# A change to a kernel

A Trainium2 kernel in raw Bass. Each change is traced through the code before it is run; then its result is given, and at the end why.

## The inputs

From the reference program:

~~~python
D_MODEL = 1024
BATCH = 1
SEQ = 2048
DEPTH = 1
DEC_BATCH = 8
DEC_SEQ = 4
PAST_LEN = 2048
PAGE_SIZE = 128
HEAD_DIM = 64
ATT_WIDTH = D_MODEL // 2
ATT_HEADS = ATT_WIDTH // HEAD_DIM
SSM_WIDTH = D_MODEL - ATT_WIDTH
SSM_CH = 16
SSM_GROUPS = SSM_WIDTH // SSM_CH
SSM_STATE = 64
DILATIONS = ((128, 1), (512, 4), (2048, 16))
MAX_SPAN = max(w for w, _ in DILATIONS)
Q_BLOCK = 128
FFN_HIDDEN = -(-8 * D_MODEL // (3 * 256)) * 256
N_MOD = 6
EPS = 1e-6
kernel_name = 'hymba_s5_longnet_decode_step'
~~~

The reference program's inputs, by name, type and shape:

~~~text
x_prompt: float32 [1, 2048, 1024]
x_sample: float32 [8, 4, 1024]
cache_k: float32 [1, 8, 2048, 8, 64]
cache_v: float32 [1, 8, 2048, 8, 64]
state_ssm_re: float32 [1, 8, 32, 64]
state_ssm_im: float32 [1, 8, 32, 64]
c_prompt: float32 [1, 1024]
c_sample: float32 [8, 1024]
norm1_g: float32 [1, 1024]
norm2_g: float32 [1, 1024]
w_ada: float32 [1, 1024, 6144]
b_ada: float32 [1, 6144]
w_in: float32 [1, 1024, 2048]
q_gain: float32 [1, 64]
k_gain: float32 [1, 64]
ssm_a_re: float32 [1, 32, 64]
ssm_a_im: float32 [1, 32, 64]
ssm_log_dt: float32 [1, 32]
ssm_b_re: float32 [1, 32, 64, 16]
ssm_b_im: float32 [1, 32, 64, 16]
ssm_c_re: float32 [1, 32, 16, 64]
ssm_c_im: float32 [1, 32, 16, 64]
ssm_d: float32 [1, 512]
w_glu: float32 [1, 512, 512]
attn_out_g: float32 [1, 512]
ssm_out_g: float32 [1, 512]
w_out: float32 [1, 1024, 1024]
w_gate: float32 [1, 1024, 2816]
w_up: float32 [1, 1024, 2816]
w_down: float32 [1, 2816, 1024]
~~~

## The kernel

This version passes the check below. Parts that the changes do not touch are left out, as marked.

~~~python
import concourse.bass as bass
from concourse import mybir
from contextlib import ExitStack
import math
F32 = mybir.dt.float32
F32R = mybir.dt.float32r
ALU = mybir.AluOpType
ACT = mybir.ActivationFunctionType
AX = mybir.AxisListType
D = 1024
SEQ = 2048
NB, TS = 8, 4
NS = NB * TS
# ... lines 14 to 19 left out
FF = 2816
# ... lines 21 to 23 left out
class Steps:
    def __init__(self, eng, sem, base=0):
        self.eng, self.sem, self.base, self.n = eng, sem, base, 0
# ... lines 27 to 29 left out
    def wait(self):
        self.eng.wait_ge(self.sem, self.base + self.n)
# ... lines 32 to 34 left out
class Pool_:
# ... lines 36 to 38 left out
    def sb(self, name, shape, dt=F32):
        return self.ctx.enter_context(self.nc.sbuf_tensor(name + self.suffix, shape, dt))
    def ps(self, name, shape):
        return self.ctx.enter_context(self.nc.psum_tensor(name + self.suffix, shape, F32))
    def sem(self, name):
        handle = self.ctx.enter_context(self.nc.semaphore(name + self.suffix))
        self.nums.append(handle.num)
        return handle
# ... lines 47 to 62 left out
    def __init__(self, add, i=None, mult=0):
        self.add, self.i, self.mult = add, i, mult
# ... lines 65 to 90 left out
def wait(eng, sem, value):
    if not isinstance(value, int) or value > 0:
        eng.wait_ge(sem, value)
# ... lines 94 to 113 left out
def attention_stage(nc, t, const):
# ... lines 115 to 167 left out
    with ExitStack() as ctx:
        P = Pool_(nc, ctx)
# ... lines 170 to 188 left out
        (turned, out_act, out_dve, scored, masked, exped, valued, oT_sb, oT_back, o_sb) = (
            P.sem("a_" + x) for x in ("turned", "outa", "outd", "sc", "mk", "ex", "pv", "ots", "otb", "ob"))
        block = ctx.enter_context(nc.Block())
        def wait_turned(eng, u):
            eng.wait_ge(turned, turn_index[u] + 1)
        def wait_out(eng, u):
            eng.wait_ge((out_dve, out_act)[by_act(u)], out_count[u])
        def turn_bank(u):
            return t_ps[turn_index[u] % 2]
        def turned_out(eng, move, u):
            wait_turned(eng, u)
# ... lines 200 to 206 left out
            else:
                i, x = u
                if i >= 2:
                    eng.wait_ge(valued, i - 1)
# ... lines 211 to 247 left out
        def _(pe):
            ident = const["ident"]
# ... lines 250 to 253 left out
            def turn_rows(u):
# ... lines 255 to 260 left out
                mm.then_inc(turned, 1)
# ... lines 262 to 276 left out
            def probs(i):
                n, quad = divmod(i, 2)
                pe.wait_ge(exped, i + 1)
                for u in units(i):
# ... lines 281 to 285 left out
                    mm.then_inc(turned, 1)
# ... lines 287 to 326 left out
        def _(act):
# ... lines 328 to 337 left out
            def oT_out(n):
# ... lines 339 to 341 left out
                act.activation(oT[:, n % 2].rearrange("p j n -> p (j n)"), o_ps[n % 2][:, :], ACT.Copy).then_inc(oT_sb, 1)
# ... lines 343 to 405 left out
def front_stage(nc, t, const, keep):
# ... lines 407 to 422 left out
    with ExitStack() as ctx:
        P = Pool_(nc, ctx)
# ... lines 425 to 465 left out
        ident, eps, sgn, nsgn = (const[v] for v in ("ident", "eps", "sgn", "nsgn"))
# ... lines 467 to 487 left out
        def load_mod_bias(eng, r):
            for c in range(4):
                n = r * W2 + c * 512
                eng.dma_start(mod[32 * c:32 * c + NC, :], b_ada_v[:, n:n + 512].broadcast_to([NC, 512])).then_inc(d_ba if r else d_ba0, 16)
        def store_mod(eng, r):
            for c in range(4):
                n = r * W2 + c * 512
                eng.dma_start(t["mod"][:, n:n + 512], mod[32 * c:32 * c + NC, :]).then_inc(d_mst, 16)
        def load_octet(eng, o):
            gs = slice(o * OCT, (o + 1) * OCT)
            for dst, (top, bottom) in ((bA, ("ssm_b_re", "ssm_b_im")), (bJ, ("ssm_b_im", "ssm_b_re"))):
                for part, name in enumerate((top, bottom)):
                    eng.dma_start(dst[part * ST:(part + 1) * ST], t[name][gs].rearrange("g n c -> n g c")).then_inc(d_oct, 16)
            for j, name in enumerate(("ssm_c_re", "ssm_c_im", "ssm_c_im", "ssm_c_re")):
                eng.dma_start(cin[:, j, :], t[name][gs].rearrange("g c n -> (g c) n")).then_inc(d_oct, 16)
        @block.sync
        def _(sp):
# ... lines 505 to 524 left out
            for n in range(T):
# ... lines 526 to 556 left out
                if n == LAST - 2:
# ... lines 558 to 560 left out
                    sp.dma_start(h[0:NS, :], t["norm1_g"].rearrange("(o n) -> o n", o=1).broadcast_to([NS, D])).then_inc(d_sg, 16)
# ... lines 562 to 584 left out
        def _(act):
# ... lines 586 to 614 left out
            def turned(n):
# ... lines 616 to 621 left out
                act.activation(hT[:, n % 2, 0, :, 0:r], hT_ps[:, :].rearrange("p (k n) -> p k n", n=128)[:, :, 0:r], ACT.Copy).then_inc(hT_hi, 1)
            def rounded(k):
                act.wait_ge(d_win[k], 16)
                act.wait_ge(s_mm, 1)
                act.activation(w[1][k][:, :], w_raw[0][k][:, :], ACT.Copy).then_inc(w_hi, 1)
            norm(0)
            act.wait_ge(spread, 1)
            act.activation(B[:, :], out_ps[:, 0:D], ACT.Copy).then_inc(s_B, 1)
# ... lines 630 to 639 left out
            for n in range(T):
# ... lines 641 to 651 left out
                if 1 <= n <= UNITS:
                    act.wait_ge(s_wt, n)
                    act.wait_ge(d_zw, 16 * (n - 1))
                    act.activation(wT[:, :, :, :].rearrange("p a g c -> p (a g c)"), psY[:, :], ACT.Copy).then_inc(s_wTo, 1)
# ... lines 656 to 658 left out
                act.activation(vu[0:r, 0:AW], out_ps[0:r, D:D + AW], ACT.Copy).then_inc(v_out, 1)
# ... lines 660 to 662 left out
                act.activation(vu[0:r, AW:D], out_ps[0:r, D + AW:2 * D], ACT.Copy).then_inc(u_out, 1)
        @block.tensor
        def _(pe):
# ... lines 666 to 715 left out
            def product(n, c, k):
# ... lines 717 to 722 left out
            def turn_w(u):
# ... lines 724 to 730 left out
                for a, v in enumerate((wA, wJ)):
                    for g in range(UG):
                        mm = pe.transpose(psY[:, (a * UG + g) * 128:(a * UG + g + 1) * 128], v[:, g].rearrange("p s c -> p (s c)"), ident[:, :])
# ... lines 734 to 755 left out
            for k in range(KT):
                pe.wait_ge(w_lo, k + 1)
                for c in range(4):
                    product(0, c, k)
                if k == 5:
                    turn(1)
            for n in range(1, T):
                pe.wait_ge(hT_lo, n + 1)
                for c in range(4):
                    pe.wait_ge((qk_normed, qk_normed, v_out, u_out)[c], n)
                    for k in range(KT):
                        product(n, c, k)
                    between(n, c)
        @block.vector
        def _(dve):
# ... lines 771 to 843 left out
            def ahead(n):
# ... lines 845 to 859 left out
            def octet(o, ps):
# ... lines 861 to 878 left out
                dve.tensor_scalar(cA[:, :, :].rearrange("p g c -> p (g c)"), ps[:, 0:128], sgn[:, :], None, ALU.mult)
                dve.tensor_scalar(cJ[:, :, :].rearrange("p g c -> p (g c)"), ps[:, 128:256], -1.0, None, ALU.mult).then_inc(s_small, 1)
                dve.wait_ge(s_small, o + 1)
            def unit(u):
# ... lines 883 to 908 left out
            def toeplitz_out(u):
# ... lines 910 to 914 left out
                for g in range(UG):
                    last = dve.scalar_tensor_tensor(m_sb[:, j + g, 0:CH], ident[0:CH, 0:CH], dT[:, u * UG + g:u * UG + g + 1],
# ... lines 917 to 925 left out
            ahead(0)
# ... lines 927 to 930 left out
            ahead(1)
            for k in range(6, KT):
                rest(k)
            for n in range(T):
# ... lines 935 to 937 left out
                if n + 1 == LAST:
                    dve.wait_ge(d_sA, 32)
                    dve.wait_ge(d_sg, 16)
                    dve.scalar_tensor_tensor(A[0:NS, :], A[0:NS, :], 1.0, h[0:NS, :], ALU.add, ALU.mult).then_inc(scaled, 1)
                    dve.wait_ge(scaled, 2)
                if 1 < n + 1 < T:
                    ahead(n + 1)
                dve.wait_ge(qk_sq, n + 1)
                dve.tensor_reduce(hss[0:r, 0, :], qk[0:r, :].rearrange("p (a d) -> p a d", d=HD), AX.X, ALU.add).then_inc(qk_ss, 1)
# ... lines 947 to 958 left out
                if n < UNITS:
                    unit(n)
# ... lines 961 to 1042 left out
def state_space_stage(nc, t, const, keep):
    UT = 4
    AHEAD_T, AHEAD_V = 3, 2
    WIDE = NCH + NB
    with ExitStack() as ctx:
        P = Pool_(nc, ctx)
# ... lines 1049 to 1067 left out
        ps_t = [P.ps(f"y_ps_t{x}", [128, 512]) for x in range(2)]
        ps_v = [[P.ps(f"y_ps_v{x}{a}", [128, 512]) for a in range(2)] for x in range(2)]
        ps_y = [P.ps(f"y_ps_y{x}", [128, 512]) for x in range(2)]
        d_w, d_t, d_m = (P.sem2("y_" + x) for x in ("dw", "dt", "dm"))
        d_u = [P.sem(f"y_du{x}") for x in range(BLKS)]
        (d_us, d_h, d_y, d_f, zeroed, grouped, trp, uTs, v_ps, gmul, gsub, hl_made, scanned, turned, fin_made, yp, ya, hinp, h0s, h0t, has, hlp, finp, tails) = (
# ... lines 1074 to 1084 left out
        def tables(g):
            b, j = divmod(g, GB)
            return zc[:, b % 2, Z_T:Z_COLS].rearrange("p (a g k) -> p a g k", a=2, g=GB)[:, :, j, :]
        def part(g, at):
            b, j = divmod(g, GB)
            return zc[:, b % 2, at + j * 128:at + (j + 1) * 128]
        @block.sync
        def _(sp):
# ... lines 1093 to 1095 left out
            def load_zc(b):
                for c0, c1, sem in ((Z_W, Z_M, d_w), (Z_T, Z_COLS, d_t), (Z_M, Z_T, d_m)):
                    sp.dma_start(zc[:, b % 2, c0:c1], t["zc"][b, :, c0:c1]).then_inc(sem[b % 2], 16)
# ... lines 1099 to 1125 left out
        def _(pool):
            pool.memset(uSg[:, :, 0:TS, :], 0.0)
            pool.memset(H[:, :, :, 0:1], 0.0).then_inc(zeroed, 1)
            for g in range(GROUPS):
# ... lines 1130 to 1136 left out
                pool.tensor_tensor(H[:, q, 1, 1:], tabs[:, 1, :], G[:, q, :], ALU.mult).then_inc(turned, 1)
# ... lines 1138 to 1140 left out
        def _(act):
            def turned_in(g):
# ... lines 1143 to 1145 left out
                act.activation(uT[:, g % UT, :], ps_t[g % 2][:, 0:WIDE], ACT.Copy).then_inc(uTs, 1)
            def group(b):
# ... lines 1148 to 1150 left out
                if b == 0:
                    act.wait_ge(d_us, 16)
                    act.activation(uSg[:, :, TS:, :].rearrange("p g s c -> p s g c"), uS[:, :, :].rearrange("p s (g c) -> p s g c", g=GROUPS), ACT.Copy)
                for h in range(HALF):
                    last = act.activation(ug[:, b % 2, h].rearrange("p g s c -> p s g c"), u[:, b % 2, h].rearrange("p s (g c) -> p s g c", g=GB), ACT.Copy)
# ... lines 1156 to 1159 left out
            for g in range(GROUPS):
# ... lines 1161 to 1165 left out
                ps = ps_y[g % 2]
                act.activation(y[:, :, :, channels(g)], ps[:, 0:256].rearrange("p (h s c) -> p h s c", h=HALF, s=LC), ACT.Gelu_apprx_tanh)
                act.activation(yS[:, :, channels(g)], ps[0:NB, 256:256 + TS * CH].rearrange("p (s c) -> p s c", s=TS),
                               ACT.Gelu_apprx_tanh).then_inc(ya, 1)
        @block.tensor
        def _(pe):
            ident = const["ident"]
            def transposes(g):
# ... lines 1174 to 1179 left out
                for h in range(HALF):
                    pe.transpose(bank[:, h * 128:(h + 1) * 128], ug[:, g // GB % 2, h, g % GB].rearrange("p s c -> p (s c)"), ident[:, :])
                pe.transpose(bank[:, NCH:WIDE], uSg[:, g].rearrange("p s c -> p (s c)"), ident[0:NB, 0:NB]).then_inc(trp, 1)
# ... lines 1183 to 1192 left out
            def outputs(g):
                ps, r = ps_y[g % 2], g % UT
# ... lines 1195 to 1201 left out
                pe.matmul(ps[0:NB, 256:256 + TS * CH], uT[:, r, NCH:WIDE], m[:, TS * CH:], start=True, stop=False)
                pe.matmul(ps[0:NB, 256:256 + TS * CH], h0[:, 0, g, :], c[:, 0:TS * CH], start=False, stop=True)
                pe.wait_ge(turned, g + 1)
                for h in range(HALF):
                    o, at = ps[:, h * 128:(h + 1) * 128], slice(h * 128, (h + 1) * 128)
# ... lines 1207 to 1210 left out
            for g in range(AHEAD_T):
                transposes(g)
                if g == 0:
                    pe.wait_ge(d_h, 64)
                    for a in range(2):
                        for r in range(2):
                            mm = pe.transpose(ps_y[0][:, a * 256 + r * 128:a * 256 + (r + 1) * 128],
                                              hin[:, r, 2 * a:2 * a + 2, :].rearrange("p a n -> p (a n)"), ident[:, :])
# ... lines 1219 to 1221 left out
            for g in range(GROUPS):
# ... lines 1223 to 1226 left out
                if g == GROUPS - 1:
                    pe.wait_ge(uTs, GROUPS)
                    pe.wait_ge(hl_made, GROUPS)
                    for r in range(2):
                        mm = pe.transpose(ps_t[0][:, r * 128:(r + 1) * 128], hl[:, r * 4:(r + 1) * 4, :].rearrange("p b g -> p (b g)"), ident[:, :])
# ... lines 1232 to 1234 left out
            pe.matmul(ps_t[1][0:GROUPS, 0:128], fin[:, 0, :], ident[:, :], start=True, stop=False)
# ... lines 1236 to 1273 left out
    name, new, dst, dstn, sem = (("cache_k", "k_new", "kt", "kn", "d_k"), ("cache_v", "v_new", "vt", "vn", "d_v"))[which]
    slot = slots[n % S_RING]
    dst, dstn, sem, seq = slot[dst], slot[dstn], slot[sem], t[name][n]
# ... lines 1277 to 1281 left out
def sample_attention_stage(nc, t, const):
# ... lines 1283 to 1289 left out
    with ExitStack() as ctx:
        P = Pool_(nc, ctx)
        slots = const["sample"] + sample_slots(nc, P, range(S_HELD, S_RING))
        kt, vt, kn, vn, d_k, d_v = ([slot[x] for slot in slots] for x in ("kt", "vt", "kn", "vn", "d_k", "d_v"))
        qs = P.sb("b_q", [NS, AW])
# ... lines 1295 to 1303 left out
        ps_t = [P.ps(f"b_ps_t{x}", [128, 512]) for x in range(3)]
        ps_s = [P.ps(f"b_ps_s{x}", [128, 512]) for x in range(3)]
        ps_p = P.ps("b_ps_p", [128, 512])
        ps_o = P.ps("b_ps_o", [128, 512])
# ... lines 1308 to 1312 left out
        def turned_out(eng, i):
            n, g = divmod(i, GT)
            if g in BY_ACT:
                eng.wait_ge(kTa, n * len(BY_ACT) + BY_ACT.index(g) + 1)
            else:
                eng.wait_ge(kTd, n * len(BY_DVE) + BY_DVE.index(g) + 1)
# ... lines 1319 to 1366 left out
        def _(pe):
            ident = const["ident"]
            rows8 = ident[:, :].rearrange("p (j i) -> p j i", i=32)[:, :, 0:ROWS8]
            def transposes(n):
                p = n % S_RING
                pe.wait_ge(d_k[p], 64 * (n // S_RING + 1))
                for g in range(GT):
# ... lines 1374 to 1378 left out
                    for j in range(PAIRS):
                        cols = slice(j * 128, (j + 1) * 128)
                        if g < S_TILES:
                            mm = pe.transpose(ps_t[i % 3][:, cols], kt[p][:, g, cols], ident[:, :])
                        else:
                            mm = pe.transpose(ps_t[i % 3][:, j * S_NEW:(j + 1) * S_NEW], kn[p][:, cols], ident[0:S_NEW, 0:S_NEW])
                    mm.then_inc(kTp, 1)
            def scores(n):
# ... lines 1387 to 1390 left out
                for b, (c0, c1) in enumerate(BANKS):
                    for j in range(PAIRS):
                        mm = pe.matmul(ps_s[b][32 * j:32 * j + 32, 0:c1 - c0], qz[:, n, j, :], kT[:, j, c0:c1], start=True, stop=True)
# ... lines 1394 to 1417 left out
            for j in range(PAIRS):
                mm = pe.transpose(ps_t[0][:, j * NS:(j + 1) * NS], qs[:, j * 128:(j + 1) * 128], ident[0:NS, 0:NS])
# ... lines 1420 to 1430 left out
        def _(act):
            def keys_out(n, gs):
                for g in gs:
# ... lines 1434 to 1437 left out
                    act.activation(keys_dst(g), keys_src(i), ACT.Copy).then_inc(kTa, 1)
            keys_out(0, BY_ACT)
            for n in range(NB):
# ... lines 1441 to 1450 left out
                act.activation(outs[:, n, :], ps_o[:, 0:128], ACT.Copy, scale=rden[:, :]).then_inc(omd, 1)
        @block.vector
        def _(dve):
# ... lines 1454 to 1462 left out
            for e in range(2):
                half = slice(e * HD, (e + 1) * HD)
                last = dve.tensor_copy(qz[half, :, :, e:ROWS8:2].rearrange("p n j t -> p j n t"),
                                       ps_t[0][half, 0:PAIRS * NS].rearrange("p (j n t) -> p j n t", j=PAIRS, n=NB))
# ... lines 1467 to 1469 left out
            for n in range(NB):
# ... lines 1471 to 1475 left out
                for b, (c0, c1) in enumerate(BANKS):
                    mx = dve.tensor_tensor_reduce(pr[:, c0:c1], ps_s[b][:, 0:c1 - c0], mask[:, c0:c1], 1.0, -3e38, ALU.add, ALU.max,
# ... lines 1478 to 1480 left out
                dve.tensor_reduce(top[:, :], tops[:, :], AX.X, ALU.max).then_inc(s_top, 1)
# ... lines 1482 to 1494 left out
RAW_C = 4
def mix_stage(nc, t, const):
    TILES = SEQ // 128 + 1
    LAST = TILES - 1
# ... lines 1499 to 1501 left out
    with ExitStack() as ctx:
        P = Pool_(nc, ctx)
        w_out = P.sb("c_wout", [128, 2, KT, D], F32R)
        w_glu = P.sb("c_wglu", [128, 2, KS, SW], F32R)
        raw = P.sb("c_raw", [128, RAW_C, D])
# ... lines 1507 to 1526 left out
        ps_yT = P.ps("c_ps_yT", [128, 512])
        ps_glu = P.ps("c_ps_glu", [128, 512])
        ps_mT = P.ps("c_ps_mT", [128, D])
        ps_w = P.ps("c_ps_w", [128, D])
        ps_h = P.ps("c_ps_h", [128, D])
        d_raw = [P.sem(f"c_draw{i}") for i in range(RAW_C)]
        d_gain, d_mod = P.sem("c_dgain"), P.sem("c_dmod")
        d_ot, d_x, d_1, d_h = P.sem2("c_dot"), P.sem2("c_dx"), P.sem2("c_d1"), const["h2_stored"]
# ... lines 1535 to 1540 left out
        def rows(n):
            return NS if n == LAST else 128
# ... lines 1543 to 1548 left out
        def piece(i):
            return raw[:, i % RAW_C, :]
# ... lines 1551 to 1555 left out
        def _(sp):
            def load_piece(i):
                if i >= RAW_C:
                    sp.wait_ge(w_lo, i - RAW_C + 1)
                if i < G_PIECES:
                    sp.dma_start(piece(i).rearrange("p (k n) -> p k n", k=2),
                                 t["w_glu"].rearrange("(k p) n -> p k n", p=128)[:, 2 * i:2 * i + 2, :]).then_inc(d_raw[i % RAW_C], 16)
                else:
                    k = i - G_PIECES
                    sp.dma_start(piece(i), t["w_out"][k * 128:(k + 1) * 128, :]).then_inc(d_raw[i % RAW_C], 16)
            def load_y(n):
                sp.dma_start(y[0:rows(n), n % 4, :], t["y"][at(n), :]).then_inc(d_y[n % 4], 16)
            def load_ot(n):
                if n == LAST:
                    sp.dma_start(ot[0:NS, n % 2, 0, 0:AW], t["att_new"]).then_inc(d_ot[n % 2], 16)
# ... lines 1571 to 1590 left out
            for which, dst in ((2, gate1), (4, A2), (3, B2)):
                load_modulation(sp, t, dst[:, 0], which, d_mod, False)
                load_modulation(sp, t, dst[0:NS, 1], which, d_mod, True)
# ... lines 1594 to 1597 left out
            for n in range(TILES):
                if n + 4 < TILES:
                    sp.wait_ge(ymd, n + 1)
                    load_y(n + 4)
                if n + 3 < TILES:
# ... lines 1603 to 1606 left out
                if 1 <= n and n + 1 < TILES:
# ... lines 1608 to 1611 left out
            for p in range(2):
                sp.wait_ge(d_1[p], 16 * ((TILES + 1 - p) // 2))
        @block.gpsimd
        def _(pool):
            for n in range(TILES):
# ... lines 1617 to 1619 left out
            for p in range(2):
                pool.wait_ge(d_h[p], 16 * ((TILES + 1 - p) // 2))
        @block.tensor
        def _(pe):
            ident = const["ident"]
            def turn_y(n):
# ... lines 1626 to 1629 left out
                for k in range(KS):
                    mm = pe.transpose(ps_yT[:, k * 128:k * 128 + r], y[0:r, n % 4, k * 128:(k + 1) * 128], ident[0:r, 0:r])
# ... lines 1632 to 1643 left out
            def turn_m(n):
# ... lines 1645 to 1648 left out
                for k in range(KT):
                    mm = pe.transpose(ps_mT[:, k * 128:k * 128 + r], m[0:r, k * 128:(k + 1) * 128], ident[0:r, 0:r])
# ... lines 1651 to 1667 left out
            def turn_h(n):
# ... lines 1669 to 1672 left out
                for k in range(KT):
                    mm = pe.transpose(ps_h[:, k * 128:k * 128 + r], h2[0:r, n % 2, k * 128:(k + 1) * 128], ident[0:r, 0:r])
                mm.then_inc(h_turned, 1)
            for n in range(-3, TILES + 1):
                for f, i in ((project, n), (turn_h, n - 1), (turn_m, n + 1), (gates, n + 2), (turn_y, n + 3)):
                    if 0 <= i < TILES:
                        f(i)
        @block.scalar
        def _(act):
            def weights(i):
                act.wait_ge(d_raw[i % RAW_C], 16 * (i // RAW_C + 1))
                if i < G_PIECES:
                    act.activation(piece_dst(i, 0), piece(i), ACT.Copy).then_inc(w_hi, 1)
                else:
# ... lines 1687 to 1689 left out
                    act.activation(piece_dst(i, 0), piece(i), ACT.Copy, scale=gain[:, k:k + 1]).then_inc(w_hi, 1)
            def y_out(n):
# ... lines 1692 to 1695 left out
                act.activation(yT[:, 0, :, 0:r], by_k(ps_yT, r), ACT.Copy).then_inc(yT_hi, 1)
# ... lines 1697 to 1718 left out
            def part_roots(n):
                r = rows(n)
                act.wait_ge(squares, 2 * n + 2)
                act.activation(ss[0:r, n % 2, 1, 0:2], ss[0:r, n % 2, 0, 0:2], ACT.Sqrt, scale=1.0 / AW, bias=const["eps"][0:r, :]).then_inc(roots, 1)
            def x1_roots(n):
                r = rows(n)
                act.wait_ge(x1_square, n + 1)
                act.activation(ss[0:r, n % 2, 1, 2:3], ss[0:r, n % 2, 0, 2:3], ACT.Sqrt, scale=1.0 / D, bias=const["eps"][0:r, :]).then_inc(x1_root, 1)
            def merge(n):
# ... lines 1728 to 1731 left out
                act.activation(m[0:r, 0:AW], oa[0:r, n % 2, :], ACT.Copy, scale=ss[0:r, n % 2, 2, 0:1]).then_inc(md, 1)
                act.activation(m[0:r, AW:], ym[0:r, :], ACT.Copy, scale=ss[0:r, n % 2, 2, 1:2]).then_inc(md, 1)
            def h_out(n):
# ... lines 1735 to 1738 left out
                act.activation(h2T[:, n % 2, 0, :, 0:r], by_k(ps_h, r), ACT.Copy).then_inc(hT_hi, 1)
            def m_out(n):
# ... lines 1741 to 1744 left out
                act.activation(mT[:, 0, :, 0:r], by_k(ps_mT, r), ACT.Copy).then_inc(mT_hi, 1)
            for i in range(G_PIECES):
                weights(i)
            for n in range(-3, TILES + 1):
                for f, i in ((gate_of, n + 1), (weigh, n + 2), (x1_squares, n - 1), (part_squares, n + 1), (x1_roots, n - 1), (part_roots, n + 1),
                             (merge, n + 1), (h_out, n - 1), (m_out, n + 1), (y_out, n + 3)):
                    if 0 <= i < TILES:
# ... lines 1752 to 1759 left out
        def _(dve):
# ... lines 1761 to 1780 left out
            def combine(n):
                if n >= 2:
                    dve.wait_ge(md, 2 * n - 2)
                if n == LAST:
                    dve.tensor_copy(oa[0:NS, n % 2, :], ot[0:NS, n % 2, 0, 0:AW]).then_inc(merged, 1)
# ... lines 1786 to 1843 left out
            for n in range(-3, TILES + 1):
                for f, i in ((gated, n + 1), (combine, n + 2), (x1_inverse, n - 1), (part_inverse, n + 1), (normed, n - 1), (residual, n), (h_rest, n - 1),
                             (m_rest, n + 1), (y_rest, n + 3), (gaps, n + 3)):
                    if n == 0 and f is residual:
                        dve.wait_ge(d_mod, 16 * 7)
                        for j, r in ((0, 128), (1, NS)):
# ... lines 1850 to 1852 left out
                    if 0 <= i < TILES:
# ... lines 1854 to 1859 left out
                        weights(i)
FB = 4
FCUTS = (((0, 512),), ((0, 512),), ((0, 512),), ((0, 272), (272, 544)))
FW = (512, 512, 512, 544)
HC = FF // 128
UP_PIECES = 2 * HC
HALF_PIECES = HC // 2
PIECES = UP_PIECES + 2 * HALF_PIECES
RAW, SPLIT = 4, 4
def ffn_stage(nc, t, const):
    UBASE = [HC * sum(len(c) for c in FCUTS[:b]) for b in range(FB + 1)]
    TILES = [[(j * 128, 128) for j in range(4)] + ([(416, NS)] if FW[b] > 512 else []) for b in range(FB)]
    TBASE = [2 * sum(len(x) for x in TILES[:b]) for b in range(FB + 1)]
    def units(b):
        return [(n, c, UBASE[b] + n * len(FCUTS[b]) + c) for n in range(HC) for c in range(len(FCUTS[b]))]
    def up_bank(b, u, j):
        return 4 * (b % 2) + 2 * (u % 2) + j
    def down_bank(b, h, j):
# ... lines 1878 to 1884 stand in the diff
    def bank_free(b, h, j):
        bank = down_bank(b, h, j)
        if h == 1:
            for i in range(len(TILES[b])):
                if down_bank(b, 0, i) == bank:
                    return None, tile_at(b, 0, i) + 1
            return UBASE[b + 1], None
        if j == 4:
            return UBASE[b + 1], None
# ... lines 1894 to 1899 stand in the diff
            eng.wait_ge((gated, upped)[i % 2], UBASE[b] + (i // 2 + 1) * len(FCUTS[b]))
        else:
            h, q = divmod(i - UP_PIECES, HALF_PIECES)
            if q < HALF_PIECES - 1:
                eng.wait_ge(w_used, (2 * b + h) * (HALF_PIECES - 1) + q + 1)
            else:
                eng.wait_ge(down, TBASE[b] + (h + 1) * len(TILES[b]))
    with ExitStack() as ctx:
        P = Pool_(nc, ctx, "_f")
        h2 = P.sb("f_h2", [128, 2, KT, 544], F32R)
        aT = P.sb("f_aT", [128, 2, HC, 544], F32R)
        raw = P.sb("f_raw", [128, RAW, 1024])
        ws = P.sb("f_ws", [128, SPLIT, 2, 1024], F32R)
        gate2 = P.sb("f_gate2", [128, 2, D])
# ... lines 1914 to 1925 stand in the diff
        @block.sync
        def _(sp):
            def load_h(b):
                if b:
                    sp.wait_ge(upped, UBASE[b])
                for k in range(KT):
                    sp.dma_start(h2[:, :, k, 0:FW[b]].bitcast(F32), t["h2T"][:, :, k, b * 512:b * 512 + FW[b]]).then_inc(d_h[k], 16)
            load_h(0)
            for b in range(FB):
                for i in range(PIECES):
# ... lines 1936 to 1941 stand in the diff
                        dst = raw[:, p % RAW, :].rearrange("p (k n) -> p k n", k=KT)
                    else:
                        h, q = divmod(i - UP_PIECES, HALF_PIECES)
                        src = t["w_down"].rearrange("(k p) n -> p k n", p=128)[:, 2 * q:2 * q + 2, h * 512:(h + 1) * 512]
                        dst = raw[:, p % RAW, :].rearrange("p (k n) -> p k n", k=2)
                    sp.dma_start(dst, src).then_inc(d_raw[p % RAW], 16)
                    if b == 0 and i == RAW - 1:
                        for j in range(2):
                            rows = (slice(0, 128), slice(96, 128))[j]
                            load_modulation(sp, t, gate2[rows, j], 5, d_g, j == 1)
                    if i == UP_PIECES + 6 and b < FB - 1:
                        load_h(b + 1)
        @block.gpsimd
        def _(pool):
            moves = [(src, new, out, s) for src, new, out in (("cache_k", "k_new", "k_sample"), ("cache_v", "v_new", "v_sample")) for s in range(NB)]
            def move(i):
                src, new, out, s = moves[i]
                pool.dma_start(t[out][s, 0:PAST - TS, :], t[src][s, TS:PAST, :]).then_inc(d_m, 16)
                pool.dma_start(t[out][s, PAST - TS:PAST, :], t[new][s * TS:(s + 1) * TS, :]).then_inc(d_m, 16)
            def load_x(b, h):
                cols = slice(h * 512, (h + 1) * 512)
                before = 16 * (b * 2 + h + (1 if b == FB - 1 and h else 0))
# ... lines 1964 to 1967 left out
                if b == FB - 1:
                    pool.dma_start(yb[96:128, 4, :], t["x1"][SEQ:ROWS, cols]).then_inc(d_x, 16)
            for b in range(FB):
                load_x(b, 0)
                for i in range(4):
                    pool.wait_ge(product, UBASE[b] + (2 + 5 * i) * len(FCUTS[b]))
                    move(4 * b + i)
                for h in range(2):
                    if h:
                        load_x(b, 1)
                    halves = 2 * b + h + 1
                    pool.wait_ge(d_x, 16 * (halves + max(0, halves - 2 * FB + 2)))
                    for j, (_, r) in enumerate(TILES[b]):
                        n = tile_at(b, h, j)
                        rows = slice(0, 128) if r == 128 else slice(96, 128)
                        pool.wait_ge(turned, n + 1)
                        if r < 128:
                            pool.wait_ge(added, n)
                        pool.tensor_tensor(yb[rows, j, :], yb[rows, j, :], tmp[rows, n % 2, :], ALU.add).then_inc(added, 1)
                    cols = slice(h * 512, (h + 1) * 512)
                    pool.wait_ge(added, tile_at(b, h, len(TILES[b]) - 1) + 1)
                    pool.dma_start(t["y_prompt"][b * 512:b * 512 + 512, cols].rearrange("(j p) n -> p j n", p=128), yb[:, 0:4, :]).then_inc(d_y, 16)
                    if b == FB - 1:
                        pool.dma_start(t["y_sample"][:, cols], yb[96:128, 4, :]).then_inc(d_y, 16)
            pool.wait_ge(d_m, 16 * 4 * NB)
# ... lines 1993 to 1998 stand in the diff
                    c0, c1 = FCUTS[b][c]
                    if u - UBASE[b] >= 2:
                        pe.wait_ge(product, u - 1)
                    elif b:
                        pe.wait_ge(turned, tile_at(b - 1, 0, 3) + 1)
                    for j in range(2):
                        p = b * PIECES + 2 * n + j
                        if c == 0:
                            pe.wait_ge(w_lo, p + 1)
                        out = ps[up_bank(b, u, j)][:, 0:c1 - c0]
                        for k in range(KT):
                            if u == UBASE[b] and j == 0:
                                pe.wait_ge(d_h[k], 16 * (b + 1))
                            for x, (a, y) in enumerate(((0, 0), (0, 1), (1, 0))):
                                mm = pe.matmul(out, ws[:, p % SPLIT, a, k * 128:(k + 1) * 128], h2[:, y, k, c0:c1],
                                               start=(k == 0 and x == 0), stop=(k == KT - 1 and x == 2))
                        mm.then_inc((gated, upped)[j], 1)
                for h in range(2):
                    for q in range(HALF_PIECES):
                        p = b * PIECES + UP_PIECES + h * HALF_PIECES + q
                        pe.wait_ge(w_lo, p + 1)
                        for k in (2 * q, 2 * q + 1):
# ... lines 2021 to 2032 stand in the diff
                                                   start=(k == 0 and x == 0), stop=(k == HC - 1 and x == 2))
                                if k == HC - 1:
# ... lines 2035 to 2040 stand in the diff
                act.wait_ge(d_raw[p % RAW], 16 * (p // RAW + 1))
# ... lines 2042 to 2047 stand in the diff
                    for p in range(SPLIT):
                        rounded(p)
                for n, c, u in units(b):
                    c0, c1 = FCUTS[b][c]
                    act.wait_ge(gated, u + 1)
                    if u >= 2:
                        act.wait_ge(product, u - 1)
                    act.activation(sl[:, u % 2, 0:c1 - c0], ps[up_bank(b, u, 0)][:, 0:c1 - c0], ACT.Silu).then_inc(silued, 1)
# ... lines 2056 to 2068 stand in the diff
                dve.wait_ge(w_hi, p + 1)
                dve.tensor_tensor(ws[:, p % SPLIT, 1], raw[:, p % RAW], ws[:, p % SPLIT, 0].bitcast(F32), ALU.subtract).then_inc(w_lo, 1)
            def scaled(b, h, j):
                _, r = TILES[b][j]
                n = tile_at(b, h, j)
                rows, g = (slice(0, 128), 0) if r == 128 else (slice(96, 128), 1)
                cols = slice(h * 512, (h + 1) * 512)
                dve.wait_ge(down, n + 1)
                if n >= 2:
                    dve.wait_ge(added, n - 1)
                dve.tensor_tensor(tmp[rows, n % 2, :], ps[down_bank(b, h, j)][rows, :], gate2[rows, g, cols], ALU.mult).then_inc(turned, 1)
            for b in range(FB):
                base = b * PIECES
# ... lines 2082 to 2087 stand in the diff
                        dve.wait_ge(added, TBASE[b] - 1 + u - UBASE[b])
                    dve.wait_ge(silued, u + 1)
                    dve.wait_ge(upped, u + 1)
                    dve.tensor_tensor(tmp[:, u % 2, 0:c1 - c0], sl[:, u % 2, 0:c1 - c0], ps[up_bank(b, u, 1)][:, 0:c1 - c0], ALU.mult).then_inc(product, 1)
                    dve.wait_ge(a_hi, u + 1)
                    dve.tensor_tensor(aT[:, 1, n, c0:c1], tmp[:, u % 2, 0:c1 - c0], aT[:, 0, n, c0:c1].bitcast(F32), ALU.subtract).then_inc(a_lo, 1)
                    if c == len(FCUTS[b]) - 1:
                        for j in range(2):
                            rest(base + 2 * n + j + SPLIT)
                if b == 0:
                    dve.wait_ge(d_g, 32)
                for h in range(2):
                    for q in range(HALF_PIECES):
                        p = base + UP_PIECES + h * HALF_PIECES + q + SPLIT
                        if p < FB * PIECES:
                            rest(p)
                    for j in range(len(TILES[b])):
                        scaled(b, h, j)
def constants(nc, P):
    ident = P.sb("ident", [128, 128])
# ... lines 2108 to 2113 left out
    with block_ctx as block:
        @block.gpsimd
        def _(pool):
            pool.memset(ident[:, :], 0.0).then_inc(s_ident, 1)
            pool.wait_ge(s_ident, 1)
            pool.affine_select(out=ident[:, :], in_=ident[:, :], compare_op=ALU.not_equal, fill=1.0,
# ... lines 2120 to 2132 left out
    return {"ident": ident, "eps": eps, "sgn": sgn, "nsgn": nsgn, "turn": turn}
def build(nc, t, stages=("proj", "ssm", "att", "satt", "mix", "ffn")):
    for name, shape in (("mod", [1 + NB, NMOD * D]), ("q", [ROWS, AW]), ("k_new", [NS, AW]), ("v_new", [NS, AW]),
                        ("u", [ROWS, SW]), ("y", [ROWS, SW]), ("zc", [BLKS, 128, Z_COLS]), ("o", [len(DILATIONS), SEQ, OROW]),
                        ("att_new", [NS, AW]), ("x1", [ROWS, D]), ("h2T", [128, 2, KT, ROWS])):
        if name not in t:
            t[name] = nc.dram_tensor("scratch_" + name, shape, F32, kind="Internal").ap()
    with ExitStack() as ctx:
        P = Pool_(nc, ctx)
        const = constants(nc, P)
        const.update(o_stored=P.sem2("o_stored"), h2_stored=P.sem2("h2_stored"), windows_moved=P.sem("windows_moved"),
                     **{"pool_" + v: P.sem("pool_" + v) for v in ("bias", "gain", "octet", "zero", "table")})
        keep = {"pw": P.sb("keep_pw", [128, 2, GROUPS, LC + 1]), "rho8": P.sb("keep_rho8", [128, GROUPS]), **const}
        if "proj" in stages:
            front_stage(nc, t, const, keep)
        if "ssm" in stages:
            state_space_stage(nc, t, const, keep)
        with ExitStack() as held:
            const["sample"] = sample_slots(nc, Pool_(nc, held), range(S_HELD))
            attention_stage(nc, t, const)
            sample_attention_stage(nc, t, const)
        if "mix" in stages:
            mix_stage(nc, t, const)
        if "ffn" in stages:
            ffn_stage(nc, t, const)
# ... lines 2158 to 2161 left out
OUTS = (('y_prompt', (SEQ, D), (1, SEQ, D)), ('y_sample', (NS, D), (NB, TS, D)),
# ... lines 2163 to 2166 left out
FLAT = {'x_prompt': (SEQ, D), 'x_sample': (NS, D), 'cache_k': (NB, PAST, AW), 'cache_v': (NB, PAST, AW),
# ... lines 2168 to 2185 left out
~~~

## The check

Each version is built for the chip and then run in the instruction-level simulator with its race detector on. The run must end, and the outputs must be finite and agree with the reference within bounds. A version can fail by a data race, a semaphore race, a deadlock, NaN or inf, wrong values, a read of memory that it has not written, or a refusal by the build. The simulator fills memory that was never written with NaN and refuses most reads of bytes that still belong to an earlier tile.

## Change 1, to the kernel above

~~~diff
--- before.py
+++ after.py
@@ -1878,7 +1878,7 @@
         near, far = 4 * (b % 2), 4 * (1 - b % 2)
         if h == 0:
             return (far + j) if j < 4 else near
-        order = [near, near + 1, near + 2, near + 3] if len(TILES[b]) == 4 else [near + 1, near + 2, near + 3, far, far + 1]
+        order = [near, near + 1, near + 2, near + 3] if len(TILES[b]) == 4 else [near + 1, near + 2, far, far + 1, near + 3]
         return order[j]
     def tile_at(b, h, j):
         return TBASE[b] + h * len(TILES[b]) + j
@@ -1894,6 +1894,8 @@
         if b == 0:
             return None, None
         return None, TBASE[b]
+    SAHEAD = 2
+    SAMPLE_FROM = (FB - 1) * PIECES + UP_PIECES
     def piece_freed(eng, p):
         b, i = divmod(p, PIECES)
         if i < UP_PIECES:
@@ -1914,12 +1916,15 @@
         sl = P.sb("f_sl", [128, 2, 512])
         tmp = P.sb("f_tmp", [128, 2, 512])
         yb = P.sb("f_y", [128, 5, 512])
+        fold = P.sb("f_fold", [128, NS])
+        aS = P.sb("f_aS", [128, HC, NS])
         ps = [P.ps(f"f_ps{x}", [128, 512]) for x in range(8)]
         d_h = [P.sem(f"f_dh{k}") for k in range(KT)]
         d_raw = [P.sem(f"f_draw{x}") for x in range(RAW)]
         d_g, d_x, d_y = P.sem("f_dg"), P.sem("f_dx"), P.sem("f_dy")
         (w_hi, w_lo, w_used, gated, upped, silued, product, a_hi, a_lo, down, turned, added) = (P.sem("f_" + v) for v in (
             "w_hi", "w_lo", "w_used", "gated", "upped", "silued", "product", "a_hi", "a_lo", "down", "scaled", "added"))
+        fold_made, in_parts, parts_out = (P.sem("f_" + v) for v in ("fold_made", "in_parts", "parts_out"))
         d_m = const["windows_moved"]
         block = ctx.enter_context(nc.Block())
         w_in = {n: t[n].rearrange("(k p) n -> p k n", p=128) for n in ("w_gate", "w_up")}
@@ -1936,6 +1941,8 @@
                     p = b * PIECES + i
                     if p >= RAW:
                         sp.wait_ge(w_lo, p - RAW + 1)
+                        if p - RAW >= SAMPLE_FROM:
+                            sp.wait_ge(in_parts, p - RAW - SAMPLE_FROM + 1)
                     if i < UP_PIECES:
                         n, j = divmod(i, 2)
                         src = w_in[("w_gate", "w_up")[j]][:, :, n * 128:(n + 1) * 128]
@@ -1993,6 +2000,29 @@
             pool.wait_ge(d_y, 16 * (2 * FB + 2))
         @block.tensor
         def _(pe):
+            def bank_ready(b, h, j):
+                unit, tile = bank_free(b, h, j)
+                if unit is not None:
+                    pe.wait_ge(product, unit)
+                if tile is not None:
+                    pe.wait_ge(turned, tile)
+            def sample_parts(b, h, q):
+                p = b * PIECES + UP_PIECES + h * HALF_PIECES + q
+                pe.wait_ge(d_raw[p % RAW], 16 * (p // RAW + 1))
+                if q == 0:
+                    bank_ready(b, h, 4)
+                for k in (2 * q, 2 * q + 1):
+                    if h == 0:
+                        pe.wait_ge(a_lo, UBASE[b] + (k + 1) * len(FCUTS[b]))
+                    c = k % 4
+                    mm = pe.matmul(ps[down_bank(b, h, 4)][32 * c:32 * c + NS, :], aS[:, k, :], raw[:, p % RAW, (k % 2) * 512:(k % 2 + 1) * 512],
+                                   start=(k < 4), stop=(k >= HC - 4))
+                mm.then_inc(in_parts, 1)
+            def sample_sum(b, h):
+                pe.wait_ge(parts_out, h + 1)
+                if h == 0:
+                    pe.wait_ge(fold_made, 1)
+                pe.matmul(ps[down_bank(b, h, 4)][96:96 + NS, :], fold[:, :], sl[:, h, :], start=True, stop=True).then_inc(down, 1)
             for b in range(FB):
                 C = len(FCUTS[b])
                 for n, c, u in units(b):
@@ -2021,12 +2051,10 @@
                             if h == 0:
                                 pe.wait_ge(a_lo, UBASE[b] + (k + 1) * C)
                             for j, (at, r) in enumerate(TILES[b]):
+                                if r < 128:
+                                    continue
                                 if k == 0:
-                                    unit, tile = bank_free(b, h, j)
-                                    if unit is not None:
-                                        pe.wait_ge(product, unit)
-                                    if tile is not None:
-                                        pe.wait_ge(turned, tile)
+                                    bank_ready(b, h, j)
                                 for x, (a, y) in enumerate(((0, 0), (0, 1), (1, 0))):
                                     mm = pe.matmul(ps[down_bank(b, h, j)][:, :], aT[:, a, k, at:at + 128],
                                                    ws[:, p % SPLIT, y, (k % 2) * 512:(k % 2 + 1) * 512],
@@ -2035,6 +2063,17 @@
                                     mm.then_inc(down, 1)
                         if q < HALF_PIECES - 1:
                             mm.then_inc(w_used, 1)
+                        if len(TILES[b]) > 4:
+                            ahead = h * HALF_PIECES + q + SAHEAD
+                            if h and q == 1:
+                                sample_sum(b, 0)
+                            if h == 0 and q == 0:
+                                for i in range(SAHEAD):
+                                    sample_parts(b, 0, i)
+                            if ahead < 2 * HALF_PIECES:
+                                sample_parts(b, *divmod(ahead, HALF_PIECES))
+                    if len(TILES[b]) > 4 and h:
+                        sample_sum(b, 1)
         @block.scalar
         def _(act):
             def rounded(p):
@@ -2042,6 +2081,9 @@
                 if p >= SPLIT:
                     piece_freed(act, p - SPLIT)
                 act.activation(ws[:, p % SPLIT, 0], raw[:, p % RAW], ACT.Copy).then_inc(w_hi, 1)
+            def parts(b, h):
+                act.wait_ge(in_parts, (h + 1) * HALF_PIECES)
+                act.activation(sl[:, h, :], ps[down_bank(b, h, 4)][:, :], ACT.Copy).then_inc(parts_out, 1)
             for b in range(FB):
                 base = b * PIECES
                 if b == 0:
@@ -2056,13 +2098,19 @@
                     if n == 0 and c == 0 and b:
                         act.wait_ge(down, TBASE[b])
                     act.wait_ge(product, u + 1)
+                    if c1 > 512:
+                        act.activation(aS[:, n, :], tmp[:, u % 2, 512 - c0:c1 - c0], ACT.Copy)
                     act.activation(aT[:, 0, n, c0:c1], tmp[:, u % 2, 0:c1 - c0], ACT.Copy).then_inc(a_hi, 1)
                     if c == len(FCUTS[b]) - 1:
                         for j in range(2):
                             rounded(base + 2 * n + j + SPLIT)
                 for i in range(UP_PIECES, PIECES):
+                    if len(TILES[b]) > 4 and i == UP_PIECES + HALF_PIECES - 1:
+                        parts(b, 0)
                     if base + i + SPLIT < FB * PIECES:
                         rounded(base + i + SPLIT)
+                if len(TILES[b]) > 4:
+                    parts(b, 1)
         @block.vector
         def _(dve):
             def rest(p):
@@ -2082,6 +2130,7 @@
                 if b == 0:
                     for p in range(SPLIT):
                         rest(p)
+                    dve.tensor_reduce(fold[:, :], const["ident"][:, :].rearrange("p (c i) -> p i c", c=4), AX.X, ALU.add).then_inc(fold_made, 1)
                 for n, c, u in units(b):
                     c0, c1 = FCUTS[b][c]
                     if b and u - UBASE[b] < 2:
~~~

### Trace

**Step 1. The hunks.**
- `down_bank`: the h=1 order of the five-tile block becomes near+1, near+2, far, far+1, near+3.
- `SAHEAD = 2`, and `SAMPLE_FROM = (FB-1)*PIECES + UP_PIECES`.
- New SBUF `fold` [128,32] and `aS` [128,22,32]; new semaphores `fold_made`, `in_parts`, `parts_out`.
- SP's load of a `raw` slot also waits on `in_parts`.
- PE: `bank_ready`, `sample_parts` (reads `aS` and `raw`, writes bank `down_bank(b,h,4)` in four quadrants), `sample_sum` (reads `fold` and `sl`, increments `down`).
- PE main loop: skips the 32-row tile, then calls the new functions after each piece.
- ACT: `parts` copies the bank into `sl[:, h]`, and a copy fills `aS`.
- DVE: one `tensor_reduce` fills `fold`.

**Step 2. Constants.** HC=22, UP_PIECES=44, HALF_PIECES=11, PIECES=44+22=66. UBASE = 0, 22, 44, 66, 110, since the last block has two cuts per n. TILES lengths are 4, 4, 4, 5, so TBASE = 0, 8, 16, 24, 34. Block 3 starts at piece 198, and SAMPLE_FROM = 198+44 = 242.

**Step 3. Banks in block 3.** b%2=1 gives near=4, far=0. For h=0 the tiles take banks 0, 1, 2, 3 and 4. For h=1 they take 5, 6, 0, 1 and 7. `bank_free(3,1,j)` gives product 110 for banks 5, 6 and 7. For j=2 (bank 0) it gives turned ≥ 24+0+1 = 25, and for j=3 (bank 1) turned ≥ 26. `bank_free(3,0,4)` gives product 110. The up banks 4 to 7 are all read by then, because each `product` increment follows `silued` and `upped`. No bank is shared without a wait here.

**Step 4. `aS`.** Only the cut (272,544) satisfies `c1 > 512`. The source is `tmp[:, u%2, 240:272]`, 32 columns, which matches NS. Could PE read `aS` before it lands? The copy precedes the `aT` copy that increments `a_hi` on ACT, which the Trainium skill's PSUM page describes as a strict FIFO with increments firing at completion. DVE waits `a_hi` before it increments `a_lo`, and PE waits `a_lo` ≥ 66+2(k+1) in the h=0 parts. The chain covers `aS` and all 22 chunks.

**Step 5. Accumulation flags.** `c = k % 4`, output partitions 32c to 32c+31. k=0..3 start each quadrant once; the last in each are k=20, 21, 18, 19, all ≥ 18. The PSUM page states that a first matmul clears bits per bank × quadrant written, so the four open groups do not clear each other. `aS`, `raw`, `fold` and `sl` are all fp32 operands in SBUF, and outputs are 512 fp32 columns, one bank.

**Step 6. `raw` reuse.** Does SP overwrite a piece before `sample_parts` reads it? Load of p=246 waits w_lo 243 and in_parts 246−4−242+1 = 1. Load of 252 waits w_lo 249 and in_parts 7. PE runs parts 0, 1, 2 after main q=0, then part q+2 after main q. Part q+2 needs piece 244+q, whose load needs in_parts q−1, already passed. This ring is closed and has no cycle of its own.

**Step 7. ACT's `parts(3,0)`.** It stands at i=54, after `rounded` of 246 to 255. It waits in_parts 11, which part 10 gives after main h=0, q=8. The ACT `rounded(255)` before it needs `piece_freed(251)`: i=53, q=9, w_used ≥ 6·10+9+1 = 70, which PE gives at main q=9. Main q=9 needs w_lo 252, available. Then the copy into `sl[:,0]` runs; ACT already waited product 110 at u=109, so the old readers of `sl` are done. `parts_out` reaches 1.

**Step 8. The next `rounded`.** Directly after `parts(3,0)`, ACT calls `rounded(198+54+4)` = `rounded(256)`, with `piece_freed(act, 252)`. There i=54, h=0, q=10, so the last branch applies: `eng.wait_ge(down, TBASE[b] + (h + 1) * len(TILES[b]))` = 24+5 = 29. Who brings `down` to 29? The main loop now does `if r < 128: continue`, so at k=21 of h=0 only four tiles increment, giving 28. The fifth is `sample_sum(3,0)`, called under `if h and q == 1`, after main pieces q=0 and q=1 of h=1.

**Step 9. Can PE reach that call?** At the end of h=0, q=10, the call is `sample_parts(3,1,1)`, p=254, whose raw load needs w_lo 251 and in_parts 9: satisfied. Then h=1, q=0, p=253: w_lo 254 is available, since `rounded(253)` ran. At k=0, j=0 and j=1 pass on product 110. At j=2, `bank_ready(3,1,2)` waits turned ≥ 25.

**Step 10. Who raises `turned` to 25?** Only `scaled`, with `.then_inc(turned, 1)`; 24 came from the first three blocks. `scaled(3,0,0)` stands in DVE's loop after the whole `for q in range(HALF_PIECES)` loop of h=0. The last trip there has p = 198+44+0+10+4 = 256, below 264, so `rest(256)` runs first: `dve.wait_ge(w_hi, p + 1)`, that is w_hi ≥ 257. That increment is `rounded(256)`.

**Step 11. The cycle.** ACT `rounded(256)` waits down 29. PE's `sample_sum(3,0)` would give it, but PE stands at turned 25 in h=1, q=0. DVE's `scaled(3,0,0)` would give that, but DVE stands at w_hi 257 in `rest(256)`, which ACT must give. Each engine takes its own instructions in program order, so none can go round. Before the change the fifth h=0 tile incremented `down` at q=10, before any h=1 wait, and 29 came without `turned`. Could another increment fill `down`? The h=1 tiles increment only at k=21, later still. GpSimd increments neither `down`, `turned` nor `w_hi`. Nothing breaks the cycle.

**Step 12. Remaining places.** `fold` reduces [128,32,4] over its last axis to [128,32], before any reader, and `fold_made` guards it. `sample_sum` overwrites quadrant 3 of bank 4 only after `parts_out`, so the ACT read is done. DVE's `scaled(3,0,4)` waits down 29, consistent with the order of increments. The SBUF growth is 128+2816 bytes per partition; the total cannot be formed with lines left out.

**Step 13. Weighing.** The accesses traced are ordered, the quadrant groups are sound and the operands look legal. The three-engine cycle depends only on program order and counts, so it is met on every schedule, in block 3 between h=0 and h=1. The forecast is that the run stops with ACT at down 29, PE at turned 25 and DVE at w_hi 257.

Verdict before the run: it deadlocks (chance of passing: 3 in 100).

### Result

The version deadlocked.

~~~text
DeadlockException: Deadlock detected!
simulate(): machine quiescent with 46 timeline(s) still parked — deadlock:
  core 0 I-16138: parked on SemWait { wait: SyncWait { sync_type: semaphore, id: 213, ant_name: Some("f_in_parts_f"), wait_mode: sem_ge_imm, wait_value: Some(14), wait_reg: None }, receive_overhead_ns: 0 }
  core 0 I-16283: parked on SemWait { wait: SyncWait { sync_type: semaphore, id: 216, ant_name: Some("f_scaled_f"), wait_mode: sem_ge_imm, wait_value: Some(25), wait_reg: None }, receive_overhead_ns: 35 }
  core 0 I-24024: parked on SemWait { wait: SyncWait { sync_type: semaphore, id: 216, ant_name: Some("f_scaled_f"), wait_mode: sem_ge_imm, wait_value: Some(25), wait_reg: None }, receive_overhead_ns: 29 }
[cut]
~~~

## Trying a fix

Steps 8 to 11 found this fault. `f_scaled_f` ≥ 25 is the `turned` wait of step 10, and `f_in_parts_f` ≥ 14 is SP's load of piece 259, with PE's count at 13. `piece_freed` must count only the four full tiles of its half.

~~~diff
--- before.py
+++ after.py
@@ -1906,5 +1906,5 @@
                 eng.wait_ge(w_used, (2 * b + h) * (HALF_PIECES - 1) + q + 1)
             else:
-                eng.wait_ge(down, TBASE[b] + (h + 1) * len(TILES[b]))
+                eng.wait_ge(down, TBASE[b] + h * len(TILES[b]) + 4)
     with ExitStack() as ctx:
         P = Pool_(nc, ctx, "_f")
~~~

`rounded(256)` now waits `down` 28, given by the last matmuls that read piece 252, so `rest(256)` and `scaled(3, 0, 0)` follow and PE gets `turned` 25 and 26. `sample_sum(3, 0)` then gives 29. Blocks 0 to 2 keep their counts, and the later `raw` loads up to piece 263 find their `in_parts` counts. What remains is a race or a wrong value in the new sample path, hidden so far; the traced accesses make that unlikely. Chance of passing: 88 in 100.

The patched version passed the check.

The run confirms that a wait for 28 breaks the cycle; the patched version was not run on a chip. The patch cures the fault and gives up no part of the change. "`piece_freed` must count only the four full tiles" is too strong: calling `sample_sum(3, 0)` at the end of h=0, before the h=1 bank waits, would also bring `down` to 29 in time by the printed code. That placement was not run.

## Why change 1 failed

The deciding rule comes from the code: each engine waits in its program order, so an increment that stands behind a wait cannot be the one that frees that wait. Before change 1 the fifth tile incremented `down` within h=0, ahead of every bank wait of h=1, and that order protected the count in `piece_freed`.

A chip would hang too; the Trainium skill's hang page lists unsatisfiable semaphore waits as a cause. Not run on a chip.

The trace in hindsight. The forecast was right. Step 8 decided it by finding the count one short, and steps 9 to 11 closed the cycle; these steps hold. The result leaves the ACT and DVE waits unseen, in the cut part. It prints two waits for `turned` 25 and names no engine; by the code PE has one in `bank_ready(3, 1, 2)` (step 9) and GpSimd has the other in `pool.wait_ge(turned, n + 1)`, where it waits outside the cycle. Step 12's space total, left open because of left-out lines, is settled by the build, since the run reached the simulator. The ordering and quadrant checks of steps 3 to 6 agree with the patched version's pass in the simulator, which says nothing of the chip.

To carry over. When a change moves a tile's semaphore increment to a later place in an engine's program, recount every wait on that semaphore, and follow each engine's instructions before the new increment for a wait that depends on the waiter.
